# A change to a kernel

A Trainium2 kernel in Tile. Each change is traced through the code before it is run; then its result is given, and at the end why.

## The inputs

From the reference program:

~~~python
D_MODEL = 1024
BATCH = 1
SEQ = 2048
DEPTH = 1
DEC_BATCH = 8
DEC_SEQ = 4
PAST_LEN = 1024
PAGE_SIZE = 128
HEAD_DIM = 64
ATT_BRANCHES = ((128, 1), (512, 4), (2048, 16))
N_BRANCH = len(ATT_BRANCHES)
HEADS_PER_BRANCH = 4
ATT_HEADS = N_BRANCH * HEADS_PER_BRANCH
D_ATT = ATT_HEADS * HEAD_DIM
SSD_HEADS = 12
SSD_HEAD_DIM = 64
D_INNER = SSD_HEADS * SSD_HEAD_DIM
SSD_GROUPS = 4
SSD_HEADS_PER_GROUP = SSD_HEADS // SSD_GROUPS
SSD_STATE = 128
CONV_WIDTH = 4
CONV_DIM = D_INNER + 2 * SSD_GROUPS * SSD_STATE
SSD_CHUNK = 128
D_MIX = D_ATT + D_INNER
D_IN_TOTAL = 3 * D_ATT + D_INNER + CONV_DIM + SSD_HEADS
D_FF = ((8 * D_MODEL + 3 * 256 - 1) // (3 * 256)) * 256
RMS_EPS = 1e-5
NEG_INF = -1e30
ATT_SCALE = HEAD_DIM ** -0.5
kernel_name = 'hybrid_dilated_attn_ssd_step'
_drawn_inputs = setup_inputs
def setup_inputs(seed: int = 0) -> dict:
    key = jax.random.key(seed)
    ks = jax.random.split(key, 20)
    f32 = jnp.float32
    nrm = lambda k, shp, sc=1.0: (jax.random.normal(k, shp, f32) * sc).astype(f32)
    caches = {}
    for i, (win, dil) in enumerate(ATT_BRANCHES):
        caches['cache_kv_d%d' % dil] = nrm(ks[2 + i], (DEPTH, DEC_BATCH, min(win, PAST_LEN), 2,
                                                     HEADS_PER_BRANCH, HEAD_DIM))
    dt0 = jnp.exp(jax.random.uniform(ks[8], (DEPTH, SSD_HEADS), f32,
                                     minval=math.log(1e-3), maxval=math.log(1e-1)))
    return {
        'x_prompt': nrm(ks[0], (BATCH, SEQ, D_MODEL)),
        'x_sample': nrm(ks[1], (DEC_BATCH, DEC_SEQ, D_MODEL)),
        'cache_kv_d1': caches['cache_kv_d1'],
        'cache_kv_d4': caches['cache_kv_d4'],
        'cache_kv_d16': caches['cache_kv_d16'],
        'state_conv': nrm(ks[5], (DEPTH, DEC_BATCH, CONV_WIDTH - 1, CONV_DIM)),
        'state_ssm': nrm(ks[6], (DEPTH, DEC_BATCH, SSD_HEADS, SSD_HEAD_DIM, SSD_STATE), 0.1),
        'norm_mix': 1.0 + nrm(ks[7], (DEPTH, D_MODEL), 0.02),
        'w_in': nrm(ks[9], (DEPTH, D_MODEL, D_IN_TOTAL), D_MODEL ** -0.5),
        'conv_w': nrm(ks[10], (DEPTH, CONV_WIDTH, CONV_DIM), CONV_WIDTH ** -0.5),
        'conv_b': nrm(ks[11], (DEPTH, CONV_DIM), 0.02),
        'dt_bias': dt0 + jnp.log(-jnp.expm1(-dt0)),
        'a_log': jnp.log(jax.random.uniform(ks[12], (DEPTH, SSD_HEADS), f32, minval=1.0, maxval=16.0)),
        'd_skip': 1.0 + nrm(ks[13], (DEPTH, SSD_HEADS), 0.1),
        'norm_ssd': 1.0 + nrm(ks[14], (DEPTH, D_INNER), 0.02),
        'w_out': nrm(ks[15], (DEPTH, D_MIX, D_MODEL), D_MIX ** -0.5),
        'norm_ffn': 1.0 + nrm(ks[16], (DEPTH, D_MODEL), 0.02),
        'w_gate_up': nrm(ks[17], (DEPTH, D_MODEL, 2 * D_FF), D_MODEL ** -0.5),
        'w_down': nrm(ks[18], (DEPTH, D_FF, D_MODEL), D_FF ** -0.5),
        'norm_final': 1.0 + nrm(ks[19], (D_MODEL,), 0.02),
    }
def setup_inputs(seed=0):
    import zlib
    import numpy as np
    out = dict(_drawn_inputs(seed))
    spreads = {}
    factors = {'norm_ssd': 4.486, 'norm_ffn': 4.456, 'norm_final': 2.834}
    for name, (base, spread) in spreads.items():
        noise = np.random.default_rng([zlib.crc32(name.encode()), seed]).standard_normal(out[name].shape)
        drawn = base * np.exp(spread * noise) if base else spread * noise
        out[name] = jnp.asarray(drawn.astype(out[name].dtype))
    for name, factor in factors.items():
        out[name] = (out[name] * factor).astype(out[name].dtype)
    return out
~~~

## The kernel

This version passes the check below. Parts that the changes do not touch are left out, as marked.

~~~python
from contextlib import ExitStack
import concourse.bass as bass
import concourse.tile as tile
from concourse import mybir
from concourse._compat import with_exitstack
from concourse.masks import make_identity
F = mybir.dt.float32
R = mybir.dt.float32r
AF = mybir.ActivationFunctionType
OP = mybir.AluOpType
PSUM = bass.MemoryType.PSUM
DRAM = bass.MemoryType.DRAM
D = 1024
SEQ = 2048
TQ = 512
NS = 32
# ... lines 17 to 21 left out
OFF_Q, OFF_K, OFF_V, OFF_Z, OFF_X, OFF_DT = 0, 768, 1536, 2304, 3072, 4864
def dap(t, off, dims):
    return bass.AP(tensor=t.tensor, offset=t.offset + off, ap=dims)
@with_exitstack
def hybrid_step(ctx: ExitStack, tc: tile.TileContext, x_prompt, x_sample, cache_kv_d1, cache_kv_d4,
# ... lines 27 to 31 left out
    dma, dma2 = nc.sync, nc.scalar
    P_KV = (p_kv_d1, p_kv_d4, p_kv_d16)
# ... lines 34 to 37 left out
    w_in, w_out, w_gate_up, w_down = w_in[0], w_out[0], w_gate_up[0], w_down[0]
    const = ctx.enter_context(tc.tile_pool(name="const", bufs=1))
    small = ctx.enter_context(tc.tile_pool(name="small", bufs=4))
    wraw = ctx.enter_context(tc.tile_pool(name="wraw", bufs=2))
    wsp = ctx.enter_context(tc.tile_pool(name="wsp", bufs=3))
    psum = ctx.enter_context(tc.tile_pool(name="psum", bufs=2, space=PSUM))
    dram = ctx.enter_context(tc.tile_pool(name="dram", bufs=1, space=DRAM))
    def open_pool(es, name, bufs=1, side="left"):
        return es.enter_context(tc.tile_pool(name=name, bufs=bufs, side=side, reuse_waits="tile"))
# ... lines 47 to 51 left out
    acD = [dram.tile([48, 128], F, name=f"acD{q}") for q in range(4)]
    acS = dram.tile([12, 32], F, name="acS")
# ... lines 54 to 57 left out
    ident = const.tile([128, 128], F, name="ident")
    make_identity(nc, ident)
# ... lines 60 to 71 left out
    tri = const.tile([128, 128], F, name="tri")
    nc.gpsimd.memset(tri, 1.0)
    nc.gpsimd.affine_select(out=tri, in_=tri, compare_op=OP.is_ge, fill=0.0, base=0,
# ... lines 75 to 80 left out
    nc.gpsimd.dma_start(dtb, dap(dt_bias, 0, [[0, 128], [1, 12]]))
    aneg = const.tile([128, 12], F, name="aneg")
    nc.gpsimd.dma_start(aneg, dap(a_log, 0, [[0, 128], [1, 12]]))
    nc.scalar.activation(aneg, aneg, AF.Exp)
    nc.vector.tensor_scalar(aneg, aneg, -1.0, None, op0=OP.mult)
    dsk = const.tile([128, 6], F, name="dsk")
    for a in range(2):
        nc.gpsimd.dma_start(dsk[64 * a:64 * a + 64, :], dap(d_skip, a, [[0, 64], [2, 6]]))
    nsd = const.tile([128, 6], F, name="nsd")
    nc.gpsimd.dma_start(nsd, dap(norm_ssd, 0, [[1, 128], [128, 6]]))
    cw = const.tile([128, 14, 5], F, name="cw")
    halo = const.tile([128, 14, 3], F, name="halo")
# ... lines 93 to 111 stand in the diff
    def mm3(ps, pairs):
        n = len(pairs)
        for i, ((sh, sl), (mh, ml)) in enumerate(pairs):
            nc.tensor.matmul(ps, sh, mh, start=i == 0, stop=False)
            nc.tensor.matmul(ps, sh, ml, start=False, stop=False)
            nc.tensor.matmul(ps, sl, mh, start=False, stop=i == n - 1)
    def rstd_of(ss, n, width):
        r = small.tile([128, 1], F, name="rstd")
# ... lines 120 to 122 left out
    def norm_T(src, n, gb, junk, xh, xl, c0):
        ss = small.tile([128, 1], F, name="ss")
        nc.scalar.activation(junk[:n], src, AF.Square, accum_out=ss[:n])
        r = rstd_of(ss, n, D)
        nc.vector.scalar_tensor_tensor(junk[:n], src, r[:n], gb[:n], op0=OP.mult, op1=OP.mult)
        for j in range(2):
            ps = bank("t")
            p3 = ps.rearrange("p (k t) -> p k t", k=4)
            for k in range(4):
                kk = 4 * j + k
                nc.tensor.transpose(p3[:, k, :n], junk[:n, kk * 128:kk * 128 + 128], ident[:n, :n])
            h = xh[:, 4 * j:4 * j + 4, c0:c0 + n]
            nc.scalar.activation(h, p3[:, :, :n], AF.Copy)
            nc.vector.tensor_tensor(xl[:, 4 * j:4 * j + 4, c0:c0 + n], p3[:, :, :n], h.bitcast(F),
                                    op=OP.subtract)
    def bcast_rows(ap, n):
        return dap(ap, 0, [[0, 128], [1, n]])
    def dt_proc(raw, n, ncol, dt_out, trim):
        g = ncol // 12
        sh = [128, ncol]
        r3 = lambda t: t[:n].rearrange("p (c h) -> p c h", h=12)
        v = small.tile(sh, F, name="dv", bufs=2)
        nc.vector.tensor_tensor(r3(v), raw, dtb[:n, None, :].to_broadcast([n, g, 12]), op=OP.add)
        e = small.tile(sh, F, name="de", bufs=2)
        nc.scalar.activation(e[:n], v[:n], AF.Abs)
        nc.scalar.activation(e[:n], e[:n], AF.Exp, scale=-1.0)
        s = small.tile(sh, F, name="dsv", bufs=2)
        nc.vector.tensor_scalar(s[:n], e[:n], 2.0, None, op0=OP.add)
        nc.vector.reciprocal(s[:n], s[:n])
        nc.vector.tensor_mul(s[:n], s[:n], e[:n])
        s2 = small.tile(sh, F, name="ds2", bufs=2)
        nc.vector.tensor_mul(s2[:n], s[:n], s[:n])
        q = small.tile(sh, F, name="dq", bufs=2)
        nc.vector.tensor_scalar(q[:n], s2[:n], 2.0 / 17, None, op0=OP.mult)
        for k in range(7, 0, -1):
            nc.vector.scalar_tensor_tensor(q[:n], q[:n], 2.0 / (2 * k + 1), s2[:n], op0=OP.add, op1=OP.mult)
        nc.vector.scalar_tensor_tensor(q[:n], q[:n], 2.0, s[:n], op0=OP.add, op1=OP.mult)
        nc.vector.scalar_tensor_tensor(dt_out, v[:n], 0.0, q[:n], op0=OP.max, op1=OP.add)
        da = small.tile(sh, F, name="da", bufs=2)
        nc.vector.tensor_tensor(r3(da), dt_out.rearrange("p (c h) -> p c h", h=12),
                                aneg[:n, None, :].to_broadcast([n, g, 12]), op=OP.mult)
        return da
    S = {}
    def sample_state(es):
        sp = es.enter_context(tc.tile_pool(name="sp", bufs=1))
        blk = sp.tile([32, 32], F, name="blk")
        nc.gpsimd.memset(blk, 1.0)
        b3 = blk.rearrange("p (b s) -> p b s", s=4)
# ... lines 171 to 174 left out
        bcs = sp.tile([32, 32], F, name="bcs")
        nc.vector.tensor_mul(bcs, blk, tri[:32, :32])
        oh = sp.tile([32, 8], F, name="oh")
        nc.vector.tensor_copy(oh, b3[:, :, 0])
        msn1 = sp.tile([32, 32], F, name="msn1")
        tr32 = sp.tile([32, 32], F, name="tr32")
        nc.gpsimd.affine_select(out=tr32, in_=blk, compare_op=OP.is_ge, fill=0.0, base=0,
                                pattern=[[-1, 32]], channel_multiplier=1)
        nc.vector.tensor_scalar(msn1, tr32, -1.0, -NEG, op0=OP.add, op1=OP.mult)
        msd = sp.tile([32, 32], F, name="msd")
        nc.vector.tensor_scalar(msd, ident[:32, :32], -1.0, -NEG, op0=OP.add, op1=OP.mult)
        spos = sp.tile([32, 1], F, name="spos")
        nc.vector.tensor_reduce(spos, tr32, axis=mybir.AxisListType.X, op=OP.add)
        nc.vector.tensor_scalar(spos, spos, -1.0, None, op0=OP.add)
        msc1 = sp.tile([32, 128], F, name="msc1")
        nc.gpsimd.iota(msc1, pattern=[[1, 128]], base=0, channel_multiplier=0,
                       allow_small_or_imprecise_dtypes=True)
        nc.vector.tensor_scalar(msc1, msc1, spos, NEG, op0=OP.is_lt, op1=OP.mult)
        uS = sp.tile([128, 14, 8, 7], F, name="uS")
        cS = sp.tile([128, 14, 32], F, name="cS")
        qs = sp.tile([128, 6, 32], F, name="qs")
# ... lines 196 to 201 stand in the diff
        acTs = sp.tile([12, 32], F, name="acTs")
        zS = sp.tile([128, 6, 32], F, name="zS")
        mS = const.tile([128, 12, 32], F, name="mS")
# ... lines 205 to 211 stand in the diff
        xh = xnp.tile([128, 8, T], R, name="xh")
        xl = xnp.tile([128, 8, T], R, name="xl")
        with ExitStack() as es:
            xin = open_pool(es, "xin", 2)
            gb = xin.tile([128, D], F, name="gb", bufs=1)
            dma2.dma_start(gb, bcast_rows(norm_mix, D))
            for i in range(5 if qi == 0 else 4):
                n = 128 if i < 4 else NS
                xt = xin.tile([128, D], F, name="xt", bufs=nb)
                dma.dma_start(xt[:n], xp[t0 + 128 * i:t0 + 128 * i + 128] if i < 4 else xs)
                junk = xin.tile([128, D], F, name="xj", bufs=1)
                norm_T(xt[:n], n, gb, junk, xh, xl, 128 * i)
        return xh, xl
    def branch_weights(stt, n, g, dst):
        nm = small.tile([128, 4, 4], F, name="nm", bufs=1)
        e = small.tile([128, 4, 3, 4], F, name="be", bufs=1)
        we = small.tile([128, 4, 3, 4], F, name="bw", bufs=1)
# ... lines 229 to 231 left out
        for br in range(3):
            nc.vector.tensor_tensor(e_[:, :, br], ng, stt[:, :, br, 0:4], op=OP.subtract)
        nc.scalar.activation(e_, e_, AF.Exp)
        for br in range(3):
# ... lines 236 to 239 left out
        for br in range(3):
            nc.vector.tensor_mul(w_[:, :, br], e_[:, :, br], ng)
        ps = bank("t")
        nc.tensor.transpose(ps[:12 * g, :n], w_.rearrange("p t b h -> p (t b h)"), ident[:n, :n])
        o = small.tile([48, 128], F, name="bo", bufs=1)
        nc.vector.tensor_copy(o[:12 * g, :n], ps[:12 * g, :n])
        dma2.dma_start(dst, o[:12 * g, :n])
    def mixers(qi, xh, xl, mix, rssd, cvp, side):
        t0 = TQ * qi
        smp = qi == 0
        T = TQ + NS if smp else TQ
        blocks = [(0, 272), (272, 272)] if smp else [(0, 512)]
        e2 = ExitStack()
        qkv = open_pool(e2, "qkv", 1)
        def g1(hi, lo, M=128):
            for c0, n in blocks:
                ps = bank("mm")
                mm3(ps[:M, :n], [((hi[:, k, :M], lo[:, k, :M]),
# ... lines 258 to 264 stand in the diff
            mx = small.tile([128, 4], F, name="mx")
            for h in range(4):
                nc.vector.tensor_tensor_reduce(out=p[:, h, :nk], in0=hd_of(h), in1=mask, scale=0.125,
                                               scalar=-3e38, op0=OP.add, op1=OP.max, accum_out=mx[:, h:h + 1])
            nc.vector.tensor_scalar(stt[:, 0:4], mx, -1.0, None, op0=OP.mult)
            for h in range(4):
# ... lines 271 to 273 left out
        def unit_band(q_of, k_of, v_of, mask, nkb, dest, stt):
# ... lines 275 to 282 left out
            pT = atp.tile([128, 2, 4, 128], F, name="pT")
            for kb in range(nkb):
                tp = bank("t")
                for h in range(4):
                    nc.tensor.transpose(tp[:, 128 * h:128 * h + 128], p[:, h, 128 * kb:128 * kb + 128], ident)
                nc.scalar.copy(pT[:, kb], tp.rearrange("p (h q) -> p h q", h=4))
            ops = bank("o")
            for i in range(2):
                for kb in range(nkb):
                    for a in range(2):
                        h = 2 * i + a
                        nc.tensor.matmul(ops[64 * a:64 * a + 64, 128 * i:128 * i + 128],
                                         v_of(kb)[:, 64 * h:64 * h + 64], pT[:, kb, h, :],
                                         start=kb == 0, stop=kb == nkb - 1)
            nc.vector.tensor_copy(dest, ops[:, :256].rearrange("p (i q) -> p i q", i=2))
        def unit16(k16, q16, v16, dest, stt):
            nk = 32 * (qi + 1)
# ... lines 300 to 307 left out
            p = softmax(m16[:, 96 - 32 * qi:128], nk,
                        lambda h: sb[h % 2][:, 128 * (h // 2):128 * (h // 2) + nk], stt)
            tp = bank("t")
            for h in range(4):
                nc.tensor.transpose(tp[:nk, 128 * h:128 * h + 128], p[:, h, :nk], ident)
            pT = atp.tile([128, 2, 4, 128], F, name="pT")
            nc.scalar.copy(pT[:nk, 0], tp[:nk].rearrange("p (h q) -> p h q", h=4))
            ops = bank("o")
            for i in range(2):
                for j in range(4):
                    for a in range(2):
                        h = 2 * i + a
                        nc.tensor.matmul(ops[64 * a:64 * a + 64, 128 * i + 32 * j:128 * i + 32 * j + 32],
                                         v16[:nk, j, 64 * h:64 * h + 64], pT[:nk, 0, h, 32 * j:32 * j + 32],
                                         start=True, stop=True)
            nc.vector.tensor_copy(dest, ops[:, :256].rearrange("p (i j q) -> p i j q", i=2, j=4))
        def kout(src_of, dst):
            tp = bank("t")
            for i in range(2):
                nc.tensor.transpose(tp[:, 128 * i:128 * i + 128], src_of(i), ident)
# ... lines 328 to 338 stand in the diff
                kn = kt[:, :, 128:640]
            else:
                kn = kt[:, :, 0:512]
            for off, t in ((OFF_Q, qt), (OFF_K, kn)):
                for i in range(2):
                    hi, lo = w_strip(w_in, off + 256 * br + 128 * i)
                    for ps, c0, n, npr in g1(hi, lo):
                        a0, a1 = c0 // dil, (c0 + npr) // dil
                        nc.scalar.copy(t[:, i].rearrange("p (r a) -> p r a", r=dil)[:, :, a0:a1],
                                       ps[:, :npr].rearrange("p (a r) -> p r a", r=dil))
                        if npr < n:
                            nc.scalar.copy((S["qs"] if off == OFF_Q else S["ks"])[:, 2 * br + i], ps[:, npr:n])
            qr = qt.rearrange("p i (r a) -> p i r a", r=dil)
            kr = kn.rearrange("p i (r a) -> p i r a", r=dil)
            kD = (None, k4D, k16D)[br]
            if br:
                for i in range(2):
                    dma2.dma_start(kD[:, i, :, na * qi:na * qi + na], kr[:, i])
# ... lines 357 to 374 stand in the diff
                if br == 0:
                    first = qi == 0 and u == 0
                    b0 = 128 * u
                    lo_ = 128 + b0 if first else b0
                    unit_band(lambda i: qt[:, i, b0:b0 + 128], lambda i: kt[:, i, lo_:b0 + 256],
                              lambda kb: vt[:, u + kb - (0 if first else 1)] if u + kb + first else v1p,
                              own[:, 128:256] if first else own,
                              1 if first else 2, num[:, :, b0:b0 + 128], st[:, u])
                elif br == 1:
                    nkb = 2 if qi else 1
                    kv = kvp.tile([128, 4, 256], F, name="kv")
                    a0 = 128 * (qi - nkb + 1)
                    for kb in range(nkb):
                        b0 = 4 * (a0 + 128 * kb)
                        dma2.dma_start(kv[:, 2 + kb], v4D[b0:b0 + 512].rearrange("(a r) c -> a r c", r=4)[:, u])
                    if qi:
                        dma2.dma_start(kv[:, 0:2], k4D[:, :, u, a0:a0 + 256])
                    unit_band(lambda i: qr[:, i, u], lambda i: kv[:, i] if qi else kr[:, i, u],
                              lambda kb: kv[:, 2 + kb], own if qi else own[:, 128:256], nkb,
                              num.rearrange("p i (a r) -> p i a r", r=4)[:, :, :, u], st[:, u])
                else:
                    nk = 32 * (qi + 1)
                    v16 = kvp.tile([128, 4, 256], F, name="kv")
                    dma2.dma_start(v16[:nk], v16D[:16 * nk].rearrange("(a r) c -> a r c", r=16)[:, 4 * u:4 * u + 4])
                    if qi:
                        k16 = kvp.tile([128, 2, 4, 128], F, name="kv")
                        for i in range(2):
                            dma2.dma_start(k16[:, i, :, :nk], k16D[:, i, 4 * u:4 * u + 4, :nk])
                    else:
                        k16 = kr[:, :, 4 * u:4 * u + 4]
                    unit16(k16, qr[:, :, 4 * u:4 * u + 4], v16,
                           num.rearrange("p i (a r) -> p i r a", r=16)[:, :, 4 * u:4 * u + 4, :], st[:, u])
                side(qi, cvp, atp)
            so = br * SEQ * 8 + t0 * 8
            if br == 0:
                dma2.dma_start(dap(stD, so, [[8, 128], [1024, 4], [1, 8]]), st)
            elif br == 1:
                dma2.dma_start(dap(stD, so, [[32, 128], [8, 4], [1, 8]]), st)
            else:
                for j in range(4):
                    dma2.dma_start(dap(stD, so + 8 * j, [[128, 32], [32, 4], [1, 8]]), st[32 * j:32 * j + 32])
            if br == 0:
                nc.vector.tensor_copy(k1p, kt[:, :, 512:640])
                nc.vector.tensor_copy(v1p, vt[:, 3])
            if br == 2 or qi == 3:
                f = 3 if br == 0 else 0
# ... lines 421 to 437 stand in the diff
        for br in range(3):
            dma2.dma_start(stt[:, :, br], dap(stD, br * SEQ * 8 + t0 * 8, [[8, 128], [1024, 4], [1, 8]]))
        branch_weights(stt, 128, 4, wD[qi])
        att.close()
        e2.close()
# ... lines 443 to 452 stand in the diff
            ps = bank("t")
            nc.tensor.transpose(ps[:, :70], cr, ident[:70, :70])
            nc.scalar.mul(cw, ps[:, :70].rearrange("p (j i) -> p i j", i=14), 0.5)
            ps = bank("t")
            for b in range(3):
                nb = 3 if b < 2 else 2
                sc = sdp.tile([126, 128], F, name="scr", bufs=1)
                dma2.dma_start(sc[:42 * nb], state_conv[0, 3 * b:3 * b + nb].rearrange(
                    "b j (i p) -> (b j i) p", p=128))
                nc.tensor.transpose(ps[:, 126 * b:126 * b + 42 * nb], sc[:42 * nb], ident[:42 * nb, :42 * nb])
# ... lines 463 to 497 stand in the diff
            for j in range(1, 4):
                nc.vector.scalar_tensor_tensor(acc, u(j), w(j), acc, op0=OP.mult, op1=OP.add)
        def xbc_strip(i, o):
            hi, lo = w_strip(w_in, OFF_X + 128 * i)
            u = cvp.tile([128, 3 + TQ], F, name="u")
            nc.vector.tensor_copy(u[:, 0:3], halo[:, i])
            for ps, c0, n, npr in g1(hi, lo):
                nc.scalar.activation(u[:, 3 + c0:3 + c0 + npr], ps[:, :npr], AF.Copy)
                if npr < n:
                    nc.vector.tensor_copy(S["uS"][:, i, :, 3:7], ps[:, npr:n].rearrange("p (b s) -> p b s", s=4))
            nc.vector.tensor_copy(halo[:, i], u[:, TQ:TQ + 3])
            acc = cvp.tile([128, TQ], F, name="acc")
# ... lines 510 to 512 left out
            if smp:
                a2 = small.tile([128, 8, 4], F, name="a2", bufs=2)
                conv(a2, lambda j: S["uS"][:, i, :, j:j + 4], i)
                t2 = small.tile([128, 8, 4], F, name="t2", bufs=2)
                nc.scalar.activation(t2, a2, AF.Tanh)
                nc.vector.scalar_tensor_tensor(S["cS"][:, i].rearrange("p (b s) -> p b s", s=4), t2, 1.0, a2,
                                               op0=OP.add, op1=OP.mult)
        def ssd_chunk(pr, st, c):
            cs = slice(128 * c, 128 * c + 128)
            first = qi == 0 and c == 0
            h0, h1 = H[:, pr, c % 2], H[:, pr, (c + 1) % 2]
            bc = sdp.tile([128, 6, 128], F, name="bc")
            dma2.dma_start(bc.rearrange("p h l -> p (h l)"),
                           dap(acD[qi], (12 * c + 6 * pr) * 128, [[0, 128], [1, 768]]))
            dc = slice(12 * c + 6 * pr, 12 * c + 6 * pr + 6)
            wd = small.tile([128, 6], F, name="wd")
            nc.vector.tensor_sub(wd, bc[:, :, 127], acu[:, dc])
# ... lines 530 to 532 left out
            for j in range(3):
                nc.tensor.transpose(xps[:, 128 * j:128 * j + 128], st[j][:, cs], ident)
            x3 = xps[:, :384].rearrange("p (h d) -> p h d", d=64)
            xdt = sdp.tile([128, 6, 64], F, name="xdt")
            xw = sdp.tile([128, 6, 64], F, name="xw")
# ... lines 538 to 540 left out
            for j in range(2):
                nc.tensor.transpose(bps[:, 128 * j:128 * j + 128], st[3 + j][:, cs], ident)
# ... lines 543 to 604 left out
        if qi == 3:
            for pr in range(2):
                hf = H[:, pr, 0].rearrange("p h d -> p (h d)")
                ps = bank("t")
                for i in range(3):
                    nc.tensor.transpose(ps[:, 128 * i:128 * i + 128], hf[:, 128 * i:128 * i + 128], ident)
                ho = sdp.tile([128, 3, 128], F, name="ho", bufs=1)
                nc.scalar.activation(ho.rearrange("p i n -> p (i n)"), ps[:, :384], AF.Copy)
                dma2.dma_start(p_ssm[0, 0, 6 * pr:6 * pr + 6].rearrange("(i h) d n -> (h d) i n", h=2), ho)
            ps = bank("t")
            nc.tensor.transpose(ps[:42, :128], halo.rearrange("p i j -> p (i j)"), ident)
            hc = sdp.tile([42, 128], F, name="hc", bufs=1)
            nc.vector.tensor_copy(hc, ps[:42, :128])
            for i in range(14):
                dma2.dma_start(p_conv[0, 0, :, 128 * i:128 * i + 128], hc[3 * i:3 * i + 3])
        sq = cvp.tile([128, TQ], F, name="sq", bufs=1)
        for i in range(6):
            hi, lo = w_strip(w_in, OFF_Z + 128 * i)
            for ps, c0, n, npr in g1(hi, lo):
                th = cvp.tile([128, TQ], F, name="acc")
                nc.scalar.activation(th[:, :n], ps[:, :n], AF.Tanh, scale=0.5)
                nc.vector.scalar_tensor_tensor(th[:, :n], th[:, :n], 1.0, ps[:, :n], op0=OP.add, op1=OP.mult)
                if npr < n:
                    nc.vector.tensor_scalar(S["zS"][:, i], th[:, npr:n], 0.5, None, op0=OP.mult)
                y = mix[:, 6 + i, c0:c0 + npr]
                nc.vector.scalar_tensor_tensor(y, th[:, :npr], 0.5, y, op0=OP.mult, op1=OP.mult)
                if i == 0:
                    nc.scalar.activation(sq[:, c0:c0 + npr], y, AF.Square)
                else:
                    nc.scalar.activation(th[:, :npr], y, AF.Square)
                    nc.gpsimd.tensor_tensor(sq[:, c0:c0 + npr], sq[:, c0:c0 + npr], th[:, :npr], op=OP.add)
        ps = bank("t")
# ... lines 637 to 641 left out
    def split_mix(pool, mix, n, name):
        mh = pool.tile([128, 12, n], R, name="mh" + name)
        ml = pool.tile([128, 12, n], R, name="ml" + name)
        for i in list(range(6, 12)) + list(range(6)):
            if i < 6:
                nc.scalar.activation(mh[:, i], mix[:, i], AF.Copy)
                nc.vector.tensor_tensor(ml[:, i], mix[:, i], mh[:, i].bitcast(F), op=OP.subtract)
            else:
                g = nsd[:, i - 6:i - 5]
                nc.scalar.activation(mh[:, i], mix[:, i], AF.Copy, scale=g)
                nc.vector.scalar_tensor_tensor(ml[:, i], mix[:, i], g, mh[:, i].bitcast(F),
                                               op0=OP.mult, op1=OP.subtract)
        return mh, ml
    def out_proj(tiles, wop):
        for s in range(4):
            ws = [wunit(w_out[512 * a:512 * a + 512, 256 * s:256 * s + 256].rearrange("(k p) c -> p k c", p=128),
                        4, wop if s % 2 else wsp) for a in (1, 2, 0)]
            ws = [ws[2], ws[0], ws[1]]
            for j, (n, (mh, ml), c0, r, res, done) in enumerate(tiles):
                tcs = slice(c0, c0 + n)
                ps = bank("s" if j % 2 else "mm")
                h = res(s)
                for half in (1, 0):
                    mm3(ps[:n, 256 * half:256 * half + 256],
                        [((mh[:, k, tcs], ml[:, k, tcs]), (ws[k // 4][0][:, k % 4], ws[k // 4][1][:, k % 4]))
                         for k in range(6 * half, 6 * half + 6)])
                nc.vector.scalar_tensor_tensor(h, ps[:n, 256:512], r, h, op0=OP.mult, op1=OP.add)
                nc.vector.tensor_add(h, h, ps[:n, 0:256])
                done(s, h)
    def sample_steps():
        qs, ks, vs, mS = S["qs"], S["ks"], S["vs"], S["mS"]
        cS, uS, dtS, acuS, sT, pT = S["cS"], S["uS"], S["dtS"], S["acuS"], S["sT"], S["pT"]
        W = {}
        def kv_tile(kvp):
            return kvp.tile([128, 2, TQ], F, name="cT", bufs=4).rearrange("p a (b c) -> p (a b) c", c=256)
        def flat(kvp, n):
            return kv_tile(kvp).rearrange("p a c -> p (a c)")[:, :n]
        def ssd_pre(kvp, sm):
            uc = flat(kvp, 336).rearrange("p (i c) -> p i c", i=14)
            nc.vector.tensor_copy(uc.rearrange("p i (b j) -> p i b j", j=3), uS[:, :, :, 4:7])
            for j in range(4):
                m = 4 if j < 3 else 2
                ps = bank("t")
                for i in range(m):
                    nc.tensor.transpose(ps[:24, 128 * i:128 * i + 128], uc[:, 4 * j + i], ident)
                o = flat(kvp, 512)
                nc.scalar.copy(o[:24, :128 * m], ps[:24, :128 * m])
                dma2.dma_start(s_conv[0].rearrange("b j c -> (b j) c")[:, 512 * j:512 * j + 128 * m],
                               o[:24, :128 * m])
            bc = W["bc"] = sm.tile([128, 12, 32], F, name="bcS", bufs=1)
            dma2.dma_start(bc.rearrange("p h l -> p (h l)"), dap(acS, 0, [[0, 128], [1, 384]]))
            ps = bank("t")
            nc.tensor.matmul(ps[:32, :12], S["blk"], S["daS"], start=True, stop=True)
            wd = W["wd"] = sm.tile([32, 12], F, name="wdS", bufs=1)
            nc.vector.tensor_sub(wd, ps[:32, :12], acuS)
            nc.scalar.activation(wd, wd, AF.Exp)
            nc.vector.tensor_mul(wd, wd, dtS)
            bt = W["bt"] = sm.tile([32, 4, 128], F, name="btS", bufs=1)
            ps = bank("t")
            for g in range(4):
                nc.tensor.transpose(ps[:32, 128 * g:128 * g + 128], cS[:, 6 + g], ident)
            nc.scalar.copy(bt.rearrange("p g n -> p (g n)"), ps[:32])
# ... lines 704 to 802 left out
        def keys(br, b):
            def f(kvp, sm):
                nk = (128, 128, 64)[br]
                kt = cached(kvp, br, b, 0)
# ... lines 807 to 813 left out
        def weights(br):
            def f(kvp, sm):
# ... lines 816 to 826 left out
                c4 = ps[:32, :4 * nk].rearrange("p (h k) -> p h k", h=4)
                if br == 0:
                    nc.vector.tensor_tensor(p[:, :, :nk], c4, S["msc1"][:, None].to_broadcast([32, 4, 128]), op=OP.add)
# ... lines 830 to 848 left out
        def values(br, b):
            def f(kvp, sm):
# ... lines 851 to 853 left out
                c0 = 4 * b
# ... lines 855 to 875 left out
        for br in range(3):
# ... lines 877 to 881 left out
        def finish(kvp, sm):
            branch_weights(S["stS"][:, None], 32, 1, wDs)
            wb = flat(kvp, 192).rearrange("p (i t) -> p i t", i=6)
            for a in range(2):
                dma2.dma_start(wb[64 * a:64 * a + 64], dap(wDs, 32 * a, [[0, 64], [64, 6], [1, 32]]))
            nc.vector.tensor_mul(mS[:, 0:6], mS[:, 0:6], wb)
            nc.vector.tensor_mul(mS[:, 6:12], mS[:, 6:12], S["zS"])
            sq = flat(kvp, 192).rearrange("p (i t) -> p i t", i=6)
            nc.scalar.activation(sq, mS[:, 6:12], AF.Square)
# ... lines 891 to 893 left out
            rS = S["rS"]
            nc.vector.tensor_scalar(rS, ps[:32, 0:1], 1.0 / 768, EPS, op0=OP.mult, op1=OP.add)
            nc.gpsimd.tensor_tensor(rS, rS, mhalf[:32], op=OP.pow)
        yield finish
    def copies():
        for br in range(3):
# ... lines 900 to 906 left out
    def half_step(half, X, right, side, se):
        smp = half == 1
        mixp, xnp = right[1], right[2]
        tiles = [(i, 128) for i in range(8)] + ([(8, NS)] if smp else [])
        row = lambda i: 1024 * half + 128 * i if i < 8 else SEQ
        main = ExitStack()
        q0, q1 = 2 * half, 2 * half + 1
        mix = mixp.tile([128, 12, TQ], F, name="mix")
        rssd = small.tile([128, 4], F, name="rssd", bufs=2)
        es = ExitStack()
        cvp = open_pool(es, "cvp", 2)
        mixers(q0, X[0], X[1], mix, rssd, cvp, side)
# ... lines 919 to 927 stand in the diff
                dma.dma_start(h, xp[row(i):row(i) + 128, 256 * s:256 * s + 256])
                return h
            return f
        def done(i):
            return lambda s, h: dma2.dma_start(hD[row(i):row(i) + 128, 256 * s:256 * s + 256], h)
        out_proj([(128, m2, 128 * i, rssd[:, i:i + 1], res(i), done(i)) for i in range(4)], wop)
        es.close()
        mix = mixp.tile([128, 12, TQ], F, name="mix")
        rssd = small.tile([128, 4], F, name="rssd", bufs=2)
        es = ExitStack()
        cvp = open_pool(es, "cvp", 2)
        mixers(q1, X[0], X[1], mix, rssd, cvp, side)
        es.close()
        right[0][1].close()
        if smp:
            se.close()
        accp = open_pool(main, "accp", 1)
# ... lines 945 to 951 stand in the diff
        right[0][0].close()
        for i in (4, 5, 6, 7) + ((8,) if smp else ()):
            dma.dma_start(acc[i][:128 if i < 8 else NS], xp[row(i):row(i) + 128] if i < 8 else xs)
        for i in range(4):
            dma.dma_start(acc[i], hD[row(i):row(i) + 128])
        hnx = ExitStack()
        fn = open_pool(hnx, "fn", 1, side="right")
        gb = fn.tile([128, D], F, name="gb")
        dma2.dma_start(gb, bcast_rows(norm_ffn, D))
        junk = fn.tile([128, D], F, name="fj")
        hA = open_pool(hnx, "hA", 1, side="right")
        TA = TQ + NS if smp else TQ
        xa = [hA.tile([128, 8, TA], R, name=f"ha{i}") for i in range(2)]
# ... lines 965 to 968 left out
        if smp:
            ol.insert(0, (NS, mS2, 0, S["rS"], lambda s: acc[8][:NS, 256 * s:256 * s + 256], lambda s, h: None))
        out_proj(ol, wop)
        es.close()
        hB = open_pool(hnx, "hB", 1, side="right")
        xb = [hB.tile([128, 8, TQ], R, name=f"hb{i}") for i in range(2)]
        if smp:
# ... lines 976 to 978 left out
        T = 1056 if smp else 1024
        fa = open_pool(main, "fa", 1)
        wdn = open_pool(main, "wdn", 2)
        gf = fa.tile([128, D], F, name="gf")
        dma2.dma_start(gf, bcast_rows(norm_final, D))
        ah = fa.tile([128, T], R, name="ah")
        al = fa.tile([128, T], R, name="al")
        sg = fa.tile([128, T], F, name="sg")
        blocks = [(xa, 0, TA // 2), (xa, TA // 2, TA // 2)] if smp else [(xa, 0, TQ)]
        blocks.append((xb, TA, TQ))
        col = lambda i: TQ if i == 8 else 128 * i if i < 4 else TA + 128 * (i - 4)
        cnt = [0]
        def down(wd):
            for i, n in tiles:
                cs = slice(col(i), col(i) + n)
                for nh in range(2):
                    ns = slice(512 * nh, 512 * nh + 512)
                    ps = bank("o" if nh else "t")
                    mm3(ps[:n], [((ah[:, cs], al[:, cs]), (wd[0][:, 0, ns], wd[1][:, 0, ns]))])
                    nc.vector.tensor_add(acc[i][:n, ns], acc[i][:n, ns], ps[:n])
        def proj(w, x, c0, n):
            c0 = c0 if x is xa else c0 - TA
            cnt[0] += 1
            ps = bank("s" if cnt[0] % 2 else "mm")
            mm3(ps[:, :n], [((w[0][:, k], w[1][:, k]), (x[0][:, k, c0:c0 + n], x[1][:, k, c0:c0 + n]))
                            for k in range(8)])
            return ps
        prev = None
        for f in range(NF):
# ... lines 1008 to 1014 stand in the diff
            prev = wunit(w_down[128 * f:128 * f + 128].unsqueeze(1), 1, wdn)
            for x, c0, n in blocks:
                ps = proj(wu, x, c0, n)
                b = fa.tile([128, 512], F, name="b", bufs=2)
                nc.vector.tensor_mul(b[:, :n], sg[:, c0:c0 + n], ps[:, :n])
                nc.scalar.activation(ah[:, c0:c0 + n], b[:, :n], AF.Copy)
# ... lines 1021 to 1027 stand in the diff
            nr = first_pools()
            nxt = x_stage(2, nr[2]), nr
        down(prev)
        for i, n in tiles:
            ss = small.tile([128, 1], F, name="ss")
            nc.scalar.activation(sg[:n, :D], acc[i][:n], AF.Square, accum_out=ss[:n])
            r = rstd_of(ss, n, D)
            nc.vector.scalar_tensor_tensor(acc[i][:n], acc[i][:n], r[:n], gf[:n], op0=OP.mult, op1=OP.mult)
            o = y_prompt[0, row(i):row(i) + n] if i < 8 else y_sample.rearrange("b s d -> (b s) d")
            dma.dma_start(o, acc[i][:n])
        main.close()
        return nxt
    def first_pools():
        a, b = ExitStack(), ExitStack()
        mixp = open_pool(a, "mixp", 1, side="right")
        xnp = open_pool(b, "xnp", 1, side="right")
        return (a, b), mixp, xnp
# ... lines 1045 to 1048 left out
    def side(qi, kvp, atp):
        if qi and not steps:
            steps.append(sample_steps())
        for _ in range(per[qi]):
            f = next(steps[0], None)
            if f:
                f(kvp, atp)
    right = first_pools()
    nxt = half_step(0, x_stage(0, right[2]), right, side, se)
    half_step(1, *nxt, side, se)
    while cps:
        o, i = cps.pop()
        dma2.dma_start(o, i)
_INS = ['x_prompt', 'x_sample', 'cache_kv_d1', 'cache_kv_d4', 'cache_kv_d16', 'state_conv', 'state_ssm',
        'norm_mix', 'w_in', 'conv_w', 'conv_b', 'dt_bias', 'a_log', 'd_skip', 'norm_ssd', 'w_out',
# ... lines 1064 to 1067 left out
def kernel(**inputs):
# ... lines 1069 to 1073 left out
    for name in _INS:
        a = _np.ascontiguousarray(inputs[name])
        arrays[f"in_{name}"] = a
        args.append(nc.dram_tensor(f"in_{name}", a.shape, mybir.dt.from_np(a.dtype), kind="ExternalInput").ap())
    for i, shape in enumerate(_OUTS):
        args.append(nc.dram_tensor(f"out_{i}", shape, F, kind="ExternalOutput").ap())
# ... lines 1080 to 1083 left out
~~~

## The check

Each version is built for the chip and then run in the instruction-level simulator with its race detector on. The run must end, and the outputs must be finite and agree with the reference within bounds. A version can fail by a data race, a semaphore race, a deadlock, NaN or inf, wrong values, a read of memory that it has not written, or a refusal by the build. The simulator fills memory that was never written with NaN and refuses most reads of bytes that still belong to an earlier tile. Tile gives a tile its slot at its first write; tiles of one tag take their slots in the order in which the code first writes them, while other ready work may be reordered; a deadlock over slots is found when the kernel is built.

## Change 1, to the kernel above

~~~diff
--- before.py
+++ after.py
@@ -93,19 +93,29 @@
     nc.gpsimd.memset(halo, 0.0)
     wdt_h = const.tile([128, 8, 12], R, name="wdt_h")
     wdt_l = const.tile([128, 8, 12], R, name="wdt_l")
+    wdr = wraw.tile([128, 8, 128], F, name="raw")[:, :, :12]
+    dma2.dma_start(wdr, w_in[:, OFF_DT:OFF_DT + 12].rearrange("(k p) c -> p k c", p=128))
+    nc.scalar.activation(wdt_h, wdr, AF.Copy)
+    nc.vector.tensor_tensor(wdt_l, wdr, wdt_h.bitcast(F), op=OP.subtract)
     H = const.tile([128, 2, 2, 6, 64], F, name="H")
     k1p = const.tile([128, 2, 128], F, name="k1p")
     v1p = const.tile([128, 256], F, name="v1p")
     def bank(tag):
         return psum.tile([128, 512], F, name=tag)
-    def wunit(src, a, pool=None):
+    def wunit(src, a, pool=None, more=None):
         raw = wraw.tile([128, a, 1024 // a], F, name="raw")
         dma.dma_start(raw, src)
         pool = pool or wsp
-        hi = pool.tile([128, a, 1024 // a], R, name="hi")
-        lo = pool.tile([128, a, 1024 // a], R, name="lo")
-        nc.scalar.activation(hi, raw, AF.Copy)
-        nc.vector.tensor_tensor(lo, raw, hi.bitcast(F), op=OP.subtract)
+        n = 1024 // a
+        w = 1024 + (12 * a if more else 0)
+        hi, lo = [pool.tile([128, 1072 if pool is wsp else 1024], R, name=s)[:, :w].rearrange("p (a c) -> p a c", a=a)
+                  for s in ("hi", "lo")]
+        h, l = hi[:, :, :n], lo[:, :, :n]
+        nc.scalar.activation(h, raw, AF.Copy)
+        nc.vector.tensor_tensor(l, raw, h.bitcast(F), op=OP.subtract)
+        if more:
+            nc.vector.tensor_copy(hi[:, :, n:], more[0][:, more[2]:more[2] + a])
+            nc.vector.tensor_copy(lo[:, :, n:], more[1][:, more[2]:more[2] + a])
         return hi, lo
     def w_strip(w, c0):
         return wunit(w[:, c0:c0 + 128].rearrange("(k p) c -> p k c", p=128), 8)
@@ -196,6 +206,7 @@
         ks = sp.tile([128, 6, 32], F, name="ks")
         vs = sp.tile([32, 3, 256], F, name="vs")
         dtS = sp.tile([32, 12], F, name="dtS")
+        dtr = sp.tile([32, 12], F, name="dtr")
         acuS = sp.tile([32, 12], F, name="acuS")
         stS = sp.tile([32, 3, 8], F, name="stS")
         daS = sp.tile([32, 12], F, name="daS")
@@ -205,7 +216,7 @@
         rS = const.tile([32, 1], F, name="rS")
         sT = sp.tile([128, 32, 4], F, name="sT")
         pT = sp.tile([128, 256], F, name="pTs")
-        S.update(zS=zS, mS=mS, rS=rS, sT=sT, pT=pT, blk=blk, bcs=bcs, oh=oh, msn1=msn1, tr32=tr32, msd=msd, spos=spos, msc1=msc1, uS=uS, cS=cS, qs=qs, ks=ks, vs=vs, dtS=dtS, acuS=acuS, stS=stS, daS=daS, acTs=acTs)
+        S.update(dtr=dtr, zS=zS, mS=mS, rS=rS, sT=sT, pT=pT, blk=blk, bcs=bcs, oh=oh, msn1=msn1, tr32=tr32, msd=msd, spos=spos, msc1=msc1, uS=uS, cS=cS, qs=qs, ks=ks, vs=vs, dtS=dtS, acuS=acuS, stS=stS, daS=daS, acTs=acTs)
     def x_stage(qi, xnp, nb=2):
         T = TQ + NS if qi == 0 else TQ
         t0 = TQ * qi
@@ -258,7 +269,7 @@
                                   (xh[:, k, c0:c0 + n], xl[:, k, c0:c0 + n])) for k in range(8)])
                 yield ps, c0, n, min(n, TQ - c0)
         att = ExitStack()
-        kvp = open_pool(att, "kvp", 4)
+        kvp = open_pool(att, "kvp", 3)
         atp = open_pool(att, "atp", 2)
         def softmax(mask, nk, hd_of, stt):
             p = atp.tile([128, 4, 256], F, name="p")
@@ -328,11 +339,31 @@
             o = atp.tile([128, 256], F, name="ko")
             nc.scalar.copy(o, tp[:, :256])
             dma2.dma_start(dst, o)
+        def steps_of_time():
+            da = dt_proc(dtr, 128, 48, dt, 0)
+            aps = bank("t")
+            nc.tensor.matmul(aps[:, :48], tri, da, start=True, stop=True)
+            nc.vector.tensor_copy(acu, aps[:, :48])
+            aps = bank("t")
+            nc.tensor.transpose(aps[:48, :128], acu, ident)
+            acT = small.tile([48, 128], F, name="acT", bufs=1)
+            nc.vector.tensor_copy(acT, aps[:48, :128])
+            dma2.dma_start(acD[qi], acT)
+            if smp:
+                da = dt_proc(S["dtr"][:, None], 32, 12, S["dtS"], 0)
+                aps = bank("t")
+                nc.vector.tensor_copy(S["daS"], da[:32])
+                nc.tensor.matmul(aps[:32, :12], S["bcs"], S["daS"], start=True, stop=True)
+                nc.vector.tensor_copy(S["acuS"], aps[:32, :12])
+                aps = bank("t")
+                nc.tensor.transpose(aps[:12, :32], S["acuS"], ident[:32, :32])
+                nc.vector.tensor_copy(S["acTs"], aps[:12, :32])
+                dma2.dma_start(acS, S["acTs"])
         def branch(br):
             dil = (1, 4, 16)[br]
             na = TQ // dil
             qt = qkv.tile([128, 2, TQ], F, name="qt", bufs=2)
-            kt = qkv.tile([128, 2, 640], F, name="kt")
+            kt = qkv.tile([128, 2, 640], F, name="kt", bufs=2)
             if br == 0:
                 if qi:
                     nc.vector.tensor_copy(kt[:, :, 0:128], k1p)
@@ -357,18 +388,31 @@
             vw = []
             c0 = OFF_V + 256 * br
             for a in range(2):
-                vw.append(wunit(w_in[512 * a:512 * a + 512, c0:c0 + 256].rearrange("(k p) c -> p k c", p=128), 4))
+                vw.append(wunit(w_in[512 * a:512 * a + 512, c0:c0 + 256].rearrange("(k p) c -> p k c", p=128), 4,
+                                more=(wdt_h, wdt_l, 4 * a) if br == 2 else None))
             vt = qkv.tile([128, 4, 256], F, name="vt")
+            wv = 268 if br == 2 else 256
             for t in range(5 if smp else 4):
                 n = 128 if t < 4 else NS
                 tc0 = 128 * t
                 ps = bank("mm")
-                mm3(ps[:n, :256], [((xh[:, k, tc0:tc0 + n], xl[:, k, tc0:tc0 + n]),
+                mm3(ps[:n, :wv], [((xh[:, k, tc0:tc0 + n], xl[:, k, tc0:tc0 + n]),
                                     (vw[k // 4][0][:, k % 4], vw[k // 4][1][:, k % 4])) for k in range(8)])
                 nc.scalar.copy(vt[:, t] if t < 4 else S["vs"][:, br], ps[:n, :256])
+                if br == 2:
+                    nc.scalar.copy(dtr[:, t] if t < 4 else S["dtr"], ps[:n, 256:268])
             vD = (None, v4D, v16D)[br]
             if br:
                 dma2.dma_start(vD[t0:t0 + TQ].rearrange("(t p) c -> p t c", p=128), vt)
+            if br == 0 and qi == 3:
+                kout(lambda i: kt[:, i, 512:640], dap(P_KV[0], 0, [[512, 128], [1, 256]]))
+            if br == 1 and qi == 3:
+                for r in range(4):
+                    kout(lambda i: kr[:, i, r], dap(P_KV[1], r * 512, [[2048, 128], [1, 256]]))
+            if br == 2:
+                for c4 in range(4):
+                    kout(lambda i: kn[:, i, 128 * c4:128 * c4 + 128],
+                         dap(P_KV[2], (t0 + 4 * c4) * 512, [[512, 4], [16 * 512, 32], [1, 256]]))
             st = atp.tile([128, 4, 8], F, name="st")
             num = mix[:, 2 * br:2 * br + 2, :TQ]
             for u in range(4):
@@ -421,17 +465,13 @@
                 o = P_KV[br]
                 row0 = (t0 + 128 * f - (SEQ - o.shape[2])) * 512 + 256
                 dma2.dma_start(dap(o, row0, [[512, 128], [128 * 512, 4 - f], [1, 256]]), vt[:, f:])
-            if br == 0 and qi == 3:
-                kout(lambda i: kt[:, i, 512:640], dap(P_KV[0], 0, [[512, 128], [1, 256]]))
-            if br == 1 and qi == 3:
-                for r in range(4):
-                    kout(lambda i: kr[:, i, r], dap(P_KV[1], r * 512, [[2048, 128], [1, 256]]))
-            if br == 2:
-                for c4 in range(4):
-                    kout(lambda i: kn[:, i, 128 * c4:128 * c4 + 128],
-                         dap(P_KV[2], (t0 + 4 * c4) * 512, [[512, 4], [16 * 512, 32], [1, 256]]))
+        dtr = cvp.tile([128, 4, 12], F, name="dtr", bufs=1)
+        dt = cvp.tile([128, 48], F, name="dt", bufs=1)
+        acu = cvp.tile([128, 48], F, name="acu", bufs=1)
         for br in (2, 1, 0):
             branch(br)
+            if br == 2:
+                steps_of_time()
         for _ in range(99 if qi == 3 else 0):
             side(qi, cvp, atp)
         stt = small.tile([128, 4, 3, 8], F, name="stt", bufs=1)
@@ -443,10 +483,6 @@
         ssd = ExitStack()
         sdp = open_pool(ssd, "sdp", 2)
         if smp:
-            wdr = sdp.tile([128, 8, 12], F, name="wdr", bufs=1)
-            dma.dma_start(wdr, w_in[:, OFF_DT:OFF_DT + 12].rearrange("(k p) c -> p k c", p=128))
-            nc.scalar.activation(wdt_h, wdr, AF.Copy)
-            nc.vector.tensor_tensor(wdt_l, wdr, wdt_h.bitcast(F), op=OP.subtract)
             cr = sdp.tile([70, 128], F, name="cr", bufs=1)
             dma2.dma_start(cr[:56], conv_w[0].rearrange("j (i p) -> (j i) p", p=128))
             dma2.dma_start(cr[56:70], conv_b.rearrange("o (i p) -> (o i) p", p=128))
@@ -463,35 +499,6 @@
             p4 = ps[:, :336].rearrange("p (b j i) -> p b j i", j=3, i=14)
             for j in range(3):
                 nc.vector.tensor_copy(S["uS"][:, :, :, j], p4[:, :, j, :].rearrange("p b i -> p i b"))
-        dtT = sdp.tile([12, T], F, name="dtT", bufs=1)
-        for ps, c0, n, npr in g1(wdt_h, wdt_l, 12):
-            nc.scalar.activation(dtT[:, c0:c0 + n], ps[:12, :n], AF.Copy)
-        dps = bank("t")
-        for c in range(4):
-            nc.tensor.transpose(dps[:, 12 * c:12 * c + 12], dtT[:, 128 * c:128 * c + 128], ident[:12, :12])
-        dt = sdp.tile([128, 48], F, name="dt", bufs=1)
-        acu = sdp.tile([128, 48], F, name="acu", bufs=1)
-        da = dt_proc(dps[:, :48].rearrange("p (c h) -> p c h", h=12), 128, 48, dt, 0)
-        aps = bank("t")
-        nc.tensor.matmul(aps[:, :48], tri, da, start=True, stop=True)
-        nc.vector.tensor_copy(acu, aps[:, :48])
-        aps = bank("t")
-        nc.tensor.transpose(aps[:48, :128], acu, ident)
-        acT = sdp.tile([48, 128], F, name="acT", bufs=1)
-        nc.vector.tensor_copy(acT, aps[:48, :128])
-        dma2.dma_start(acD[qi], acT)
-        if smp:
-            dps = bank("t")
-            nc.tensor.transpose(dps[:32, :12], dtT[:, 512:544], ident[:12, :12])
-            da = dt_proc(dps[:32, None, :12], 32, 12, S["dtS"], 0)
-            aps = bank("t")
-            nc.vector.tensor_copy(S["daS"], da[:32])
-            nc.tensor.matmul(aps[:32, :12], S["bcs"], S["daS"], start=True, stop=True)
-            nc.vector.tensor_copy(S["acuS"], aps[:32, :12])
-            aps = bank("t")
-            nc.tensor.transpose(aps[:12, :32], S["acuS"], ident[:32, :32])
-            nc.vector.tensor_copy(S["acTs"], aps[:12, :32])
-            dma2.dma_start(acS, S["acTs"])
         def conv(acc, u, i):
             w = lambda j: cw[:, i, j:j + 1]
             nc.scalar.activation(acc, u(0), AF.Identity, bias=w(4), scale=w(0))
@@ -919,9 +926,9 @@
         es.close()
         es = ExitStack()
         g2 = open_pool(es, "g2", 1)
-        wop = open_pool(es, "wo", 3)
+        wop = open_pool(es, "wo", 2)
         m2 = split_mix(g2, mix, TQ, "")
-        X = x_stage(q1, xnp, 1)
+        X = x_stage(q1, xnp, 2)
         def res(i):
             def f(s):
                 h = g2.tile([128, 256], F, name="hx", bufs=2)
@@ -945,7 +952,7 @@
         acc = [accp.tile([128, D], F, name=f"acc{i}") for i, n in tiles]
         es = ExitStack()
         g2 = open_pool(es, "g2", 1)
-        wop = open_pool(es, "wo", 3)
+        wop = open_pool(es, "wo", 2)
         m2 = split_mix(g2, mix, TQ, "")
         if smp:
             mS2 = split_mix(g2, S["mS"], NS, "s")
@@ -1008,7 +1015,7 @@
             wg = w_strip(w_gate_up, 128 * f)
             for x, c0, n in blocks:
                 ps = proj(wg, x, c0, n)
-                nc.scalar.activation(sg[:, c0:c0 + n], ps[:, :n], AF.Silu)
+                act = nc.scalar.activation(sg[:, c0:c0 + n], ps[:, :n], AF.Silu)
             if prev is not None:
                 down(prev)
             wu = w_strip(w_gate_up, DFF + 128 * f)
@@ -1021,7 +1028,8 @@
                 nc.vector.tensor_tensor(al[:, c0:c0 + n], b[:, :n], ah[:, c0:c0 + n].bitcast(F), op=OP.subtract)
             if cps:
                 o, i = cps.pop()
-                dma2.dma_start(o, i)
+                with tc.issue_after(act.ins):
+                    dma2.dma_start(o, i)
         hnx.close()
         nxt = None
         if half == 0:
~~~

### Trace

1. Hunks in order.
- Setup: `wdr` becomes a slice of a `wraw` "raw" tile; `wdt_h`, `wdt_l` are filled at the start.
- `wunit`: gains `more`; "hi"/"lo" in `wsp` grow from 1024 to 1072 words.
- `sample_state`: new `dtr` [32, 12], stored in `S`.
- `mixers`: `kvp` goes from 4 buffers to 3.
- `steps_of_time`: new, with `dt_proc`, two PSUM "t" banks, `acT` in `small`, a DMA to `acD[qi]`, and the sample twin. "kt" gets 2 buffers.
- V projection: 268 columns for branch 2, with a copy to `dtr`.
- `kout` calls move ahead of the attention units. `dtr`, `dt`, `acu` come from `cvp`.
- The old `wdr` load and dt block in the SSD part are removed.
- `half_step`: both `wo` pools go from 3 buffers to 2; `x_stage(q1, xnp, 2)`.
- FFN: the copy DMA sits under `tc.issue_after(act.ins)`.

2. Setup hunk. `wraw.tile([128, 8, 128])[:, :, :12]` is filled by `dma2.dma_start(wdr, ...)` over exactly [128, 8, 12]. The ACT copy to `wdt_h` and the VectorE subtraction to `wdt_l` read only those bytes. Both targets are const tiles, written before any branch reads them. The operands of both compute instructions are in SBUF and what they read is written first, so nothing here is unwritten or illegal.

3. `wunit` shapes. For a=8, w=1024 and `rearrange("p (a c) -> p a c", a=a)` gives c=128. For a=1, c=1024. For a=4 with `more`, w = 1024 + 48 = 1072 and c = 268, so `hi[:, :, 256:]` is [128, 4, 12]. The source `more[0][:, 0:4]` for a=0, and `[:, 4:8]` for a=1, is [128, 4, 12]. For a=4 without `more`, c=256. Is any read column unwritten? Columns 0..255 come from `raw`, 256..267 from the copies, and `mm3` reads `[:, k % 4]`, 268 wide only when `br == 2`. Everything read is written.

4. V projection for branch 2. `ps[:n, :268]` is 1072 bytes, inside one 2 KiB bank. The PSUM page in the Trainium skill limits one matmul output to one bank, which holds. Trips: t=0 gives n=128 and `dtr[:, 0]`; t=3 gives `dtr[:, 3]`; t=4, only when `smp`, gives n=32 and `S["dtr"]`, a [32, 12] tile matching `ps[:32, 256:268]`. ScalarE may read PSUM. Row t holds tokens 128t..128t+127, the same token-in-chunk layout that the old transposes gave. K order matches too: k // 4 selects the unit and 4a + k % 4 the row of `wdt`.

5. `steps_of_time`. It runs after `branch(2)`, which is first in `(2, 1, 0)`, so all of `dtr` is written by then. `dt_proc(dtr, 128, 48, dt, 0)` takes raw [128, 4, 12], equal to `r3(v)`. `S["dtr"][:, None]` is [32, 1, 12], with g = 1. `dt` and `acu` are local names of `mixers`, assigned before the calls, and `ssd_chunk` reads `acu` under that name. `cvp` is opened by `half_step` and closed after `mixers`, so those bytes outlive the SSD part. The matmul operands `tri` and `da` are F as in the removed block, and `acD[qi]` is still written ahead of the `bc` load. No value or lifetime is lost.

6. "kt" and "kv". Branch 2 with qi > 0 writes `v16` then `k16` under tag "kv", two live per u; the third slot serves the next u's `v16`, and the following `k16` takes the first freed slot. Two live tiles within three slots cannot block. Branch 1 needs one. The side work's `kv_tile` uses tag "cT" with its own `bufs=4`.

7. Moved `kout`. `kt`, `kn`, `kr` are written by the K loop above. In `kout` the tile "ko" has atp's two slots, with a DMA as its only later reader. `kt[:, :, 512:640]` is written when qi=3, since `kn = kt[:, :, 128:640]`. Safe.

8. `wo` with two buffers. `out_proj` is printed whole and unchanged:
`ws = [wunit(..., 4, wop if s % 2 else wsp) for a in (1, 2, 0)]`.
For s=0 three units go to `wsp`, which has `bufs=3`: enough. For s=1 all three go to `wop`. The tiles in `wunit` are requested by `pool.tile([...], R, name=s)` with no `bufs`, so tags "hi" and "lo" each have the pool's count, now 2.
First writes at s=1: a=1 takes hi slot 0, a=2 takes slot 1, and a=0 must wait until the a=1 tile is released. Question: can a=1 be released before a=0 is needed?

9. The readers settle it. `ws = [ws[2], ws[0], ws[1]]` makes ws[0] the a=0 unit, ws[1] the a=1 unit, ws[2] the a=2 unit. For the first tile j=0, `for half in (1, 0)`:
- half 1, k = 6..11: k // 4 is 1 for 6 and 7, then 2 for 8..11. Units a=1 and a=2, both present, so these matmuls can run.
- half 0, k = 0..5: k // 4 is 0 for 0..3, so a=0, then 1 for 4 and 5, so a=1.
The a=1 tile therefore has readers at k=4 and 5 of half 0. Those accumulate into the same `ps[:n, 0:256]` that k=0 opens with `start=i == 0`, and k=0 reads the a=0 tile. So k=4 follows k=0, k=0 needs a=0's `hi` written, that write needs the a=1 slot, and the slot's release needs k=4. The wait closes on itself.

10. Is there an escape through reordering? Moving other ready work does not help: k=4 depends on k=0 through the accumulating PSUM output, and tiles j=1..3 also read a=1. Could a=0 take the slot of a=2 instead? The a=2 tile is read at half 1 of j=0, 1, 2 and 3. The half 1 of j=1..3 could in principle run ahead only through `bank("s" if j % 2 else "mm")`, where each tag has 2 slots and j=0..3 use each tag twice. However, tiles of one tag get slots in first-write order, and even were a=2 freed, TensorE would have to run j=1..3 half 1 before j=0 half 0. The a=2 release follows all its readers in the written program, with j=0 half 0 between them on the same in-order engine. Step 9's claim that only slot 0 matters is thus widened: slot 1 could help only under an issue order that the code does not write. The "lo" tag has the same two slots and the same cycle.

11. Remaining places. `x_stage(q1, xnp, 2)` enlarges "xt" by 4096 bytes, while each `wo` pool gives back 8192; the full SBUF total cannot be formed from the printed lines. `act` is bound before the copy DMA, which `dma2` issues on the ScalarE queue, the engine of that activation, after it in program order, so the added edge closes no cycle. The second `wo` pool, in the later `out_proj(ol, wop)`, repeats the shortage at its s=1.

12. Weighing. The dt path, the 268-column projection and the moved stores close. The two-slot `wo` pool against three simultaneously needed units fails at the first `out_proj`, s=1, of the first half, independent of data. Slot cycles are found when the kernel is built, so nothing would be simulated. A space refusal is the only nearby rival, and no printed line supports it. The forecast is a deadlock over the "hi"/"lo" slots of `wo`.

Verdict before the run: it deadlocks (chance of passing: 4 in 100).

### Result

The version deadlocked.

~~~text
DeadlockException: Deadlock detected!
Tile hi_21704 (needed by I-21706, InstActivation from kernel.py::114) is waiting for a slot of tag 'hi' (without tag= or offset=, a tile's tag is its name) of pool 'wo' (bufs=2); all of that tag's slots are held by hi_21692, hi_21698.
Tile mm_21864 (needed by I-21865, InstMatmult from kernel.py::125) is waiting for a slot of tag 'mm' (without tag= or offset=, a tile's tag is its name) of pool 'psum' (bufs=2); all of that tag's slots are held by mm_21708, mm_21786.
Tile s_21960 (needed by I-21961, InstMatmult from kernel.py::125) is waiting for a slot of tag 's' (without tag= or offset=, a tile's tag is its name) of pool 'psum' (bufs=2); all of that tag's slots are held by s_21747, s_21825.
Tile raw_22122 (needed by I-22123, InstDMACopy from kernel.py::107) is waiting for a slot of tag 'raw' (without tag= or offset=, a tile's tag is its name) of pool 'wraw' (bufs=2); all of that tag's slots are held by raw_21702, raw_22116.
If the tiles on a line above must be live at the same time, raise bufs= for their tag or give some of them another tag.
  line 1088, in kernel: with tile.TileContext(nc) as tc:
~~~

## Trying a fix

Step 8 names the shortage, but step 10 denies an escape that exists. hi_21704 is the a=0 unit behind hi_21692 (a=1) and hi_21698 (a=2). The `half` 1 matmuls of every output tile read only those two, so with four tiles they can run ahead in the four "mm" and "s" banks and free a=2. The names mm_21708, s_21747, mm_21786, s_21825, mm_21864 stand 39 apart: one bank, 36 matmuls and two VectorE steps, without loads or stores. That is the `out_proj(ol, wop)` with the sample tile inserted; its fifth tile, mm_21864, finds no "mm" bank, so a=2 stays held. A repair must give each `s` three slots at once. Dealing units over the five slots of `wsp` and `wop` does so at both calls and keeps `wo` at two.

~~~diff
--- before.py
+++ after.py
@@ -663,5 +663,5 @@
         for s in range(4):
             ws = [wunit(w_out[512 * a:512 * a + 512, 256 * s:256 * s + 256].rearrange("(k p) c -> p k c", p=128),
-                        4, wop if s % 2 else wsp) for a in (1, 2, 0)]
+                        4, wop if (3 * s + i) % 5 > 2 else wsp) for i, a in enumerate((1, 2, 0))]
             ws = [ws[2], ws[0], ws[1]]
             for j, (n, (mh, ml), c0, r, res, done) in enumerate(tiles):
~~~

Units 3, 4, 8 and 9 go to `wop`, the others to `wsp`. The four values of `s` then take 3, 1, 2 and 2 `wsp` slots and 0, 2, 1 and 1 `wop` slots. No unit waits for one of its own `s`, so program order alone completes. No pool grows. What remains is a second fault hidden by the failed build, such as a wrong value in the moved step-size path, whose printed lines appear sound. Chance of passing: 85 in 100.

The patched version passed the check.

The run confirms that the dealt units end the deadlock and that no second fault was hidden; the patched version was not run on a chip. The patch cures the fault for the check and keeps `wo` at two. The a=0 unit of s=1 now waits for a `wsp` slot that s=0 used. "A repair must give each `s` three slots at once" is too strong: freeing a=2 before a=0 is needed would also do.

## Why change 1 failed

A tile waits while every slot of its tag is held, and Tile finds such a cycle when the kernel is built. Two slots for three units is a deadlock only if neither held unit can be released without the third. a=1 cannot, since half 0 reads it after a=0. a=2 can, once the half 1 matmuls of all output tiles are done, which takes an open PSUM bank for each output tile, because a bank is kept until its half 0 has been added. Four banks serve four tiles and not five. Before change 1 `wo` had three slots, so no unit waited for another unit of its own s.

On a chip. The build stops while the instructions are being ordered, so no program exists and nothing reaches a chip.

The trace in hindsight. The forecast of a deadlock over the slots of `wo` was right. Step 8 found the shortage, but its "must wait until the a=1 tile is released" is false: the release of a=2 serves too. Step 9's "that write needs the a=1 slot" is false for the same reason, so its "The wait closes on itself" does not follow from those two units alone.

Step 10 places "j=0 half 0 between them on the same in-order engine". The held banks show that the build had ordered half 1 of j=1..3 ahead of it. Its "Moving other ready work does not help" is therefore false too: with four output tiles that order frees a=2.

Step 12's "fails at the first `out_proj`, s=1, of the first half" is false: the build stopped at the later call of the second half. Its "three simultaneously needed units" is false as well, since a=2 can be finished before a=0 is needed. Step 11 named the later `out_proj(ol, wop)`, with "repeats the shortage", but neither step counted its extra tile against the banks. The rest of `ol` is left out; its insert is printed.

To carry over. When a pool's `bufs` is cut below the number of tiles one loop trip needs, check which of them can be released first and whether the largest tile list, here five against two "mm" and two "s" banks, still lets that release happen.
